# A change to a kernel

A Trainium2 kernel in Tile for eight cores. Each change is traced through the code before it is run; then its result is given, and at the end why.

## The reference

~~~python
import jax, jax.numpy as jnp
from jax import lax
import numpy as np
D_MODEL = 2048
BATCH = 1
SEQ = 512
DEPTH = 1
CHUNK = 64
Q_BLOCK = 128
HEAD_DIM = 128
N_HEADS = 4
BRANCH_W = N_HEADS * HEAD_DIM
N_BRANCH = 3
LEFT_CHUNKS = 8
BAND = (LEFT_CHUNKS + 1) * CHUNK
MAX_REL = 128
N_REL = 2 * MAX_REL + 1
QKVG_COLS = N_BRANCH * 4 * BRANCH_W
IN_COLS = QKVG_COLS + N_HEADS + N_BRANCH * D_MODEL
EPS = 1e-6
NEG = -1e30
kernel_name = "hybrid_fox_chunkrel_stickbreak_gated"
def rmsnorm(x, g):
    xf = x.astype(jnp.float32)
    y = xf * lax.rsqrt(jnp.mean(xf * xf, axis=-1, keepdims=True) + EPS)
    return (y * g.astype(jnp.float32)).astype(x.dtype)
def to_heads(t):
    b, s, _ = t.shape
    return t.reshape(b, s, N_HEADS, HEAD_DIM).transpose(0, 2, 1, 3)
def from_heads(o):
    b, h, s, d = o.shape
    return o.transpose(0, 2, 1, 3).reshape(b, s, h * d)
def to_blocks(t, size):
    b, h, s, d = t.shape
    return t.reshape(b, h, s // size, size, d).transpose(2, 0, 1, 3, 4)
def from_blocks(o):
    nb, b, h, size, d = o.shape
    return o.transpose(1, 2, 0, 3, 4).reshape(b, h, nb * size, d)
def forgetting_attention(q, k, v, f_logit):
    b, h, s, d = q.shape
    nb = s // Q_BLOCK
    scale = d ** -0.5
    log_f = jax.nn.log_sigmoid(f_logit.astype(jnp.float32))
    c = jnp.cumsum(log_f, axis=1).transpose(0, 2, 1)
    outs = []
    for i in range(nb):
        lo, hi = i * Q_BLOCK, (i + 1) * Q_BLOCK
        logits = jnp.einsum('bhqd,bhkd->bhqk', q[:, :, lo:hi], k[:, :, :hi]).astype(jnp.float32) * scale
        logits = logits + c[:, :, lo:hi, None] - c[:, :, None, :hi]
        mask = jnp.arange(hi)[None, :] <= jnp.arange(lo, hi)[:, None]
        logits = jnp.where(mask, logits, NEG)
        p = jax.nn.softmax(logits, axis=-1).astype(v.dtype)
        outs.append(jnp.einsum('bhqk,bhkd->bhqd', p, v[:, :, :hi]))
    return jnp.concatenate(outs, axis=2)
def chunked_relpos_attention(q, k, v, rel_bias):
    b, h, s, d = q.shape
    nc = s // CHUNK
    scale = d ** -0.5
    pad = LEFT_CHUNKS * CHUNK
    kp = jnp.pad(k, ((0, 0), (0, 0), (pad, 0), (0, 0)))
    vp = jnp.pad(v, ((0, 0), (0, 0), (pad, 0), (0, 0)))
    qi_pos = jnp.arange(CHUNK)
    band_pos = jnp.arange(BAND)
    rel = pad + qi_pos[:, None] - band_pos[None, :]
    idx = jnp.clip(rel, -MAX_REL, MAX_REL) + MAX_REL
    bias = rel_bias[:, idx].astype(jnp.float32)
    def chunk(args):
        qc, ci = args
        start = ci * CHUNK
        kb = lax.dynamic_slice_in_dim(kp, start, BAND, axis=2)
        vb = lax.dynamic_slice_in_dim(vp, start, BAND, axis=2)
        logits = jnp.einsum('bhqd,bhkd->bhqk', qc, kb).astype(jnp.float32) * scale + bias
        valid = (start - pad + band_pos) >= 0
        logits = jnp.where(valid, logits, NEG)
        p = jax.nn.softmax(logits, axis=-1).astype(v.dtype)
        return jnp.einsum('bhqk,bhkd->bhqd', p, vb)
    o = lax.map(chunk, (to_blocks(q, CHUNK), jnp.arange(nc)))
    return from_blocks(o)
def stick_breaking_attention(q, k, v):
    b, h, s, d = q.shape
    nb = s // Q_BLOCK
    scale = d ** -0.5
    ar = jnp.arange(Q_BLOCK)
    upper = (ar[:, None] >= ar[None, :]).astype(jnp.float32)
    hp = lax.Precision.HIGHEST
    outs = []
    for i in range(nb):
        nk = i + 1
        lo, hi = i * Q_BLOCK, nk * Q_BLOCK
        z = jnp.einsum('bhqd,bhkd->bhqk', q[:, :, lo:hi], k[:, :, :hi]).astype(jnp.float32) * scale
        mask = jnp.arange(hi)[None, :] < jnp.arange(lo, hi)[:, None]
        lk = jnp.where(mask, jax.nn.log_sigmoid(-z), 0.0).reshape(b, h, Q_BLOCK, nk, Q_BLOCK)
        r_in = jnp.einsum('bhqnk,kj->bhqnj', lk, upper, precision=hp)
        tot = r_in[..., 0]
        nbk = jnp.arange(nk)
        later_m = (nbk[:, None] > nbk[None, :]).astype(jnp.float32)
        later = jnp.einsum('bhqm,mn->bhqn', tot, later_m, precision=hp)
        r = (r_in + later[..., None]).reshape(b, h, Q_BLOCK, hi)
        a = jnp.where(mask, jnp.exp(z + r), 0.0).astype(v.dtype)
        outs.append(jnp.einsum('bhqk,bhkd->bhqd', a, v[:, :, :hi]))
    return jnp.concatenate(outs, axis=2)
def hybrid_layer(x, norm_g, w_in, b_f, b_gate, qk_norm_g, rel_bias, w_up, w_out):
    b, s, _ = x.shape
    hn = rmsnorm(x, norm_g)
    proj = jnp.einsum('bsd,dc->bsc', hn, w_in)
    br = proj[..., :QKVG_COLS].reshape(b, s, N_BRANCH, 4, BRANCH_W)
    f_logit = proj[..., QKVG_COLS:QKVG_COLS + N_HEADS] + b_f
    gates = jax.nn.sigmoid(proj[..., QKVG_COLS + N_HEADS:] + b_gate).reshape(b, s, N_BRANCH, D_MODEL)
    qa = rmsnorm(to_heads(br[:, :, 0, 0]), qk_norm_g[0])
    ka = rmsnorm(to_heads(br[:, :, 0, 1]), qk_norm_g[1])
    ya = forgetting_attention(qa, ka, to_heads(br[:, :, 0, 2]), f_logit)
    qb = rmsnorm(to_heads(br[:, :, 1, 0]), qk_norm_g[2])
    kb = rmsnorm(to_heads(br[:, :, 1, 1]), qk_norm_g[3])
    yb = chunked_relpos_attention(qb, kb, to_heads(br[:, :, 1, 2]), rel_bias)
    yc = stick_breaking_attention(to_heads(br[:, :, 2, 0]), to_heads(br[:, :, 2, 1]),
                                  to_heads(br[:, :, 2, 2]))
    ys = jnp.stack([from_heads(ya), from_heads(yb), from_heads(yc)], axis=2)
    ys = ys * jax.nn.silu(br[:, :, :, 3])
    up = jnp.einsum('bsnw,nwd->bsnd', ys, w_up)
    merged = jnp.sum(gates * up, axis=2)
    return x + jnp.einsum('bsd,de->bse', merged, w_out)
def setup_float32(seed: int = 0) -> dict:
    key = jax.random.key(0)
    ks = jax.random.split(key, 10)
    f32 = jnp.float32
    x = jax.random.normal(ks[0], (BATCH, SEQ, D_MODEL), f32)
    norm_g = 1.0 + 0.02 * jax.random.normal(ks[1], (DEPTH, D_MODEL), f32)
    w_in = jax.random.normal(ks[2], (DEPTH, D_MODEL, IN_COLS), f32) * D_MODEL ** -0.5
    b_f = 3.0 + 0.1 * jax.random.normal(ks[3], (DEPTH, N_HEADS), f32)
    b_gate = 0.02 * jax.random.normal(ks[4], (DEPTH, N_BRANCH * D_MODEL), f32)
    qk_norm_g = 1.0 + 0.02 * jax.random.normal(ks[5], (DEPTH, 4, HEAD_DIM), f32)
    rel_bias = 0.5 * jax.random.normal(ks[6], (DEPTH, N_HEADS, N_REL), f32)
    w_up = jax.random.normal(ks[7], (DEPTH, N_BRANCH, BRANCH_W, D_MODEL), f32) * BRANCH_W ** -0.5
    w_out = jax.random.normal(ks[8], (DEPTH, D_MODEL, D_MODEL), f32) * D_MODEL ** -0.5
    return {"x": x, "norm_g": norm_g, "w_in": w_in, "b_f": b_f, "b_gate": b_gate,
            "qk_norm_g": qk_norm_g, "rel_bias": rel_bias, "w_up": w_up, "w_out": w_out}
def reference_float32(x, norm_g, w_in, b_f, b_gate, qk_norm_g, rel_bias, w_up, w_out):
    for layer in range(DEPTH):
        x = hybrid_layer(x, norm_g[layer], w_in[layer], b_f[layer], b_gate[layer],
                         qk_norm_g[layer], rel_bias[layer], w_up[layer], w_out[layer])
    return x
_drawn_inputs = setup_float32
def setup_float32(seed=0):
    import zlib
    import numpy as np
    out = dict(_drawn_inputs(seed))
    spreads = {}
    factors = {'norm_g': 7.098, 'b_f': 22.229, 'b_gate': 8.0, 'qk_norm_g': 8.0, 'rel_bias': 3.167}
    for name, (base, spread) in spreads.items():
        noise = np.random.default_rng([zlib.crc32(name.encode()), seed]).standard_normal(out[name].shape)
        drawn = base * np.exp(spread * noise) if base else spread * noise
        out[name] = __import__('jax').numpy.asarray(drawn.astype(out[name].dtype))
    for name, factor in factors.items():
        out[name] = (out[name] * factor).astype(out[name].dtype)
    return out
def setup_inputs():
    return {k: jnp.asarray(v).astype(jnp.bfloat16) for k, v in setup_float32(0).items()}
def reference(**inputs):
    out = reference_float32(**{k: v.astype(jnp.float32) for k, v in inputs.items()})
    return jax.tree.map(lambda v: v.astype(jnp.bfloat16), out)
~~~

## The kernel

This version passes the check below.

~~~python
import numpy as np
import concourse.bass as bass
from concourse import mybir
from concourse.libnrt import (
    PhysicalAddress,
    get_dma_mask_from_physical,
    logical_to_physical_core_id,
)
from concourse.kernels.custom_comms.operand import DstId, remote_transfer
F32 = mybir.dt.float32
BF = mybir.dt.bfloat16
HF = mybir.dt.float16
ACT = mybir.ActivationFunctionType
OP = mybir.AluOpType
NEG = -1e30
G8 = [list(range(8))]
EPS = 1e-6
SCALE = 128.0 ** -0.5
def input_shard_spec():
    q = ("core_b", "hbm")
    return {
        "x": (None, "core_a", None),
        "b_f": (None, q),
        "rel_bias": (None, q, None),
        "w_up": (None, None, None, q),
        "w_out": (None, None, q),
    }
def _phys(arm, rank):
    base = arm.logical - arm.logical % 8
    return logical_to_physical_core_id(base + rank, arm.node_id_4, trn_type="TRN2")
def _engines(mask, taken, n):
    free = [e for e in range(16) if (mask & ~taken) >> e & 1][:n]
    assert len(free) == n, (hex(mask), hex(taken), n)
    return sum(1 << e for e in free)
def send(tc, name, dst_of, targets_of, src, per, n_in, dst_all, expected=3000):
    with tc.collective(replica_groups=G8, shared_outs=[dst_all], sems=1, stream=name) as cc:
        (recv,) = cc.sems
        for arm in tc.SwitchCoreId([mybir.EngineType.Pool], n=256):
            me = arm.logical % 8
            transfers, taken = [], 0
            for t in targets_of(me):
                pd = _phys(arm, t)
                m = _engines(get_dma_mask_from_physical(arm.pa.phys, pd), taken, per)
                taken |= m
                pa = PhysicalAddress.from_phys(pd)
                transfers.append(
                    remote_transfer(
                        dst_ids=[DstId(rid=pa.rid, pnc=pa.pnc)],
                        dma_engine_mask=m,
                        remote_sem=recv.sem,
                        src=src,
                        dst=dst_of(me, t),
                    )
                )
            cc.remote_dma_fused(transfers)
            if n_in(me):
                cc.wait_inc(recv, n_in(me), acquire=[dst_all], expected_ns=expected)
def kernel(tc, ins, outs):
    nc = tc.nc
    x, w_in = ins["x"], ins["w_in"]
    out = outs[0]
    table = np.zeros((2, 1), np.float32)
    table[0, 0] = NEG
    etab = nc.inline_tensor(table)
    text = nc.dram_tensor("text_ext", [1, 512], BF)
    with (
        tc.sbuf_pool(name="c", bufs=1) as cp,
        tc.sbuf_pool(name="s", bufs=2) as sp,
        tc.sbuf_pool(name="w", bufs=3) as wp,
        tc.psum_pool(name="mm", bufs=3) as pm,
        tc.psum_pool(name="lg", bufs=2) as plg,
        tc.psum_pool(name="tr", bufs=2) as ptr,
        tc.psum_pool(name="sm", bufs=1) as psm,
    ):
        pid = nc.sync.partition_id()
        hp = nc.sync.snap(pid % 4)
        he = nc.sync.snap(pid // 4)
        rel = [hp] + [nc.sync.snap((hp + i) % 4) for i in (1, 2, 3)]
        nc.scalar.preload_act_table_set("natural_log_exp_and_others")
        bulk = []
        def load(depth, **kw):
            d = nc.sync.dma_start(**kw)
            if len(bulk) >= depth:
                tc.add_manual_dep(
                    d.ins, bulk[-depth].ins.name,
                    mybir.DependencyInfo(mybir.DependencyClass.Sync, mybir.DependencyReason.DATA),
                    reason="bound the bytes queued on the DMA engines",
                )
            bulk.append(d)
        xt = cp.tile([128, 2, 2048], BF, name="xt", tag="xt")
        for tb in range(2):
            nc.sync.dma_start(out=xt[:, tb, :], in_=x[0, tb * 128:(tb + 1) * 128, :])
        rows = cp.tile([32, 128], BF, name="rows")
        nc.scalar.dma_start(out=rows[0:16, :], in_=ins["norm_g"][0].rearrange("(k p) -> k p", p=128))
        nc.scalar.dma_start(out=rows[16:20, :], in_=ins["qk_norm_g"][0])
        bg = ins["b_gate"][0].rearrange("(n q t p) -> q n t p", n=3, q=4, p=128)
        for n in range(3):
            nc.sync.dma_start(
                out=rows[20 + 4 * n:24 + 4 * n, :],
                in_=bg[bass.ds(hp, 1), n].rearrange("q t p -> (q t) p"),
            )
        em = cp.tile([128, 1], F32, name="em")
        nc.sync.dma_start(out=em[:], in_=etab[bass.ds(he, 1), :].broadcast_to([128, 1]))
        wv = w_in[0].rearrange("(k p) c -> p k c", p=128)
        wq = {}
        order = (2, 0, 1)
        wg = cp.tile([128, 3, 16, 512], BF, name="wg")
        wf = cp.tile([128, 16, 1], BF, name="wf")
        def load_gate(n):
            for k in range(0, 16, 4):
                load(3, out=wg[:, n, k:k + 4, :],
                     in_=wv[:, k:k + 4, bass.ds(hp * 512 + (6148 + n * 2048), 512)])
        for n in order:
            wq[n] = wp.tile([128, 16, 4, 128], BF, name=f"wq{n}", tag="w")
            src = wv[:, :, n * 2048:(n + 1) * 2048].rearrange("p k (c j) -> p k c j", c=4)
            step = 4 if n == 2 else 8
            for k in range(0, 16, step):
                for c in range(4):
                    load(5 if n == 2 else 3, out=wq[n][:, k:k + step, c, :],
                         in_=src[:, k:k + step, c, bass.ds(hp * 128, 128)])
            if n == 2:
                load_gate(2)
                nc.sync.dma_start(out=wf[:], in_=wv[:, :, bass.ds(hp + 6144, 1)], allow_slow_non_contiguous=True)
        load_gate(0)
        load_gate(1)
        bfb = cp.tile([128, 1], BF, name="bfb")
        nc.gpsimd.dma_start(out=bfb[:], in_=ins["b_f"][:, :].broadcast_to([128, 1]))
        tcb = cp.tile([128, 1], BF, name="tcb")
        rb = ins["rel_bias"]
        nc.gpsimd.dma_start(out=tcb[:], in_=rb[0, :, 256:257].broadcast_to([128, 1]))
        trow = cp.tile([1, 512], BF, name="trow")
        nc.gpsimd.memset(trow[:], 0.0)
        nc.gpsimd.dma_start(out=trow[:, 0:257], in_=rb[0, :, :])
        nc.gpsimd.tensor_scalar(trow[:, 257:512], trow[:, 257:512], trow[:, 256:257], None, OP.add)
        nc.gpsimd.dma_start(out=text[:, :], in_=trow[:])
        hank = cp.tile([128, 256], BF, name="hank")
        nc.gpsimd.dma_start(out=hank[:], in_=bass.AP(text, 1, [[1, 128], [1, 256]]))
        def eye(dt, name, anti=False):
            t = cp.tile([128, 128], dt, name=name)
            nc.gpsimd.memset(t[:], 0.0)
            nc.gpsimd.affine_select(
                out=t[:], in_=t[:], compare_op=OP.not_equal, fill=1.0,
                base=-127 if anti else 0, pattern=[[1 if anti else -1, 128]], channel_multiplier=1,
            )
            return t
        epsb = cp.tile([128, 1], F32, name="epsb")
        nc.vector.memset(epsb[:], EPS)
        idh, idb, ida = eye(HF, "idh"), eye(BF, "idb"), eye(BF, "ida", True)
        tri = cp.tile([128, 256], F32, name="tri")
        nc.gpsimd.memset(tri[:], 1.0)
        nc.gpsimd.affine_select(out=tri[:, 0:128], in_=tri[:, 0:128], compare_op=OP.is_ge, fill=0.0,
                                base=0, pattern=[[1, 128]], channel_multiplier=-1)
        ntri = cp.tile([128, 256], F32, name="ntri")
        nc.gpsimd.memset(ntri[:], -1.0)
        nc.gpsimd.affine_select(out=ntri[:, 128:256], in_=ntri[:, 128:256], compare_op=OP.is_gt, fill=0.0,
                                base=0, pattern=[[-1, 128]], channel_multiplier=1)
        dA = cp.tile([128, 128], F32, name="dA")
        nc.gpsimd.memset(dA[:], 0.0)
        nc.gpsimd.affine_select(out=dA[:], in_=dA[:], compare_op=OP.is_ge, fill=NEG,
                                base=0, pattern=[[-1, 128]], channel_multiplier=1)
        zero = cp.tile([128, 512], F32, name="zero")
        nc.gpsimd.memset(zero[:], 0.0)
        one = cp.tile([128, 128], F32, name="one")
        nc.gpsimd.memset(one[:], 1.0)
        bC = [cp.tile([128, 512], BF, name=f"bC{q}") for q in range(2)]
        for q in range(2):
            nc.gpsimd.tensor_scalar(bC[q][:, 0:256], zero[:, 0:256], em[:], None, OP.add)
            o = 256 + 128 * q
            if q:
                nc.gpsimd.memset(bC[q][:, 256:384], 0.0)
            nc.gpsimd.affine_select(out=bC[q][:, o:o + 128], in_=zero[:, 0:128], compare_op=OP.is_gt, fill=NEG,
                                    base=0, pattern=[[-1, 128]], channel_multiplier=1)
        ss = cp.tile([128, 2, 2], F32, name="ss")
        rr = cp.tile([128, 2], F32, name="rr")
        xn = cp.tile([128, 2, 2048], HF, name="xn", tag="xn")
        for tb in range(2):
            r = rr[:, tb:tb + 1]
            nc.scalar.activation(xn[:, tb, 0:1024], xt[:, tb, 0:1024], ACT.Square, accum_out=ss[:, tb, 0:1])
            nc.vector.tensor_tensor_reduce(xn[:, tb, 1024:2048], xt[:, tb, 1024:2048], xt[:, tb, 1024:2048], 1.0, 0.0,
                                           OP.mult, OP.add, ss[:, tb, 1:2])
            nc.vector.tensor_tensor(r, ss[:, tb, 0:1], ss[:, tb, 1:2], OP.add)
            nc.scalar.activation(r, r, ACT.Ln, bias=epsb[:], scale=1.0 / 2048)
            nc.scalar.activation(r, r, ACT.Exp, scale=-0.5)
            nc.vector.tensor_scalar(xn[:, tb, :], xt[:, tb, :], r, None, OP.mult)
        cols = cp.tile([128, 32], F32, name="cols")
        pt = ptr.tile([128, 32], BF, name="tr")
        nc.tensor.transpose(pt[:], rows[:], idb[0:32, 0:32])
        nc.vector.tensor_copy(cols[:], pt[:])
        qsc = cp.tile([128, 4], F32, name="qsc")
        nc.vector.tensor_copy(qsc[:], cols[:, 16:20])
        for j in (0, 2):
            nc.vector.tensor_scalar(qsc[:, j:j + 1], cols[:, 16 + j:17 + j], SCALE, None, OP.mult)
        hb = cp.tile([128, 12], F32, name="hb")
        nc.vector.tensor_scalar(hb[:], cols[:, 20:32], 0.5, None, OP.mult)
        hn = cp.tile([128, 16, 256], HF, name="hn")
        for k0 in (0, 8):
            for tb in range(2):
                pt = ptr.tile([128, 8, 128], HF, name="tr")
                for j in range(8):
                    nc.tensor.transpose(pt[:, j, :], xn[:, tb, (k0 + j) * 128:(k0 + j + 1) * 128], idh[:])
                dst = hn[:, k0:k0 + 8, tb * 128:(tb + 1) * 128]
                if k0 == 0 or tb == 0:
                    nc.vector.tensor_tensor(dst, pt[:], cols[:, k0:k0 + 8].unsqueeze(2).broadcast_to([128, 8, 128]), OP.mult)
                else:
                    for j in range(8):
                        nc.scalar.activation(dst[:, j, :], pt[:, j, :], ACT.Copy, scale=cols[:, k0 + j:k0 + j + 1])
        bB = [cp.tile([128, 512], BF, name=f"bB{q}") for q in range(2)]
        pt = ptr.tile([128, 2, 128], BF, name="tr")
        for j in range(2):
            nc.tensor.transpose(pt[:, j, :], hank[:, j * 128:(j + 1) * 128], ida[:])
        toep = cp.tile([128, 2, 128], F32, name="toep")
        nc.vector.tensor_copy(toep[:], pt[:])
        tcf = cp.tile([128, 1], F32, name="tcf")
        nc.gpsimd.tensor_tensor(tcf[:], tcb[:], em[:], OP.add)
        nc.gpsimd.tensor_scalar(bB[0][:, 0:128], zero[:, 0:128], tcf[:], None, OP.add)
        nc.gpsimd.tensor_scalar(bB[0][:, 128:256], toep[:, 1, :], em[:], None, OP.add)
        nc.gpsimd.tensor_scalar(bB[1][:, 0:256], zero[:, 0:256], tcf[:], None, OP.add)
        nc.gpsimd.tensor_copy(bB[1][:, 256:384], toep[:, 1, :])
        for q in range(2):
            o = 256 + 128 * q
            nc.gpsimd.tensor_copy(bB[q][:, o:o + 128], toep[:, 0, :])
            nc.gpsimd.memset(bB[q][0:64, o + 64:o + 128], NEG)
        qT = cp.tile([128, 3, 256], HF, name="qT")
        kvo = [cp.tile([128, 516], HF, name=f"kvo{n}") for n in range(3)]
        kvx = [cp.tile([128, 516], HF, name=f"kvx{n}") for n in range(3)]
        def kT(t):
            return t[:, 0:256]
        def vv(t):
            return t[:, 256:512].bitcast(BF).rearrange("p (b d) -> p b d", b=2)
        def spv(t):
            return t[:, 512:516].bitcast(F32)
        th = cp.tile([128, 3, 2, 4, 128], HF, name="th")
        def gates(n):
            for dt in range(4):
                ps = pm.tile([128, 512], F32, name="mm")
                for k in range(16):
                    nc.tensor.matmul(ps[:, 0:256], wg[:, n, k, dt * 128:(dt + 1) * 128], hn[:, k, :],
                                     start=(k == 0), stop=(k == 15))
                j = n * 4 + dt
                nc.scalar.activation(th[:, n, :, dt, :], ps[:, 0:256].rearrange("p (b s) -> p b s", b=2),
                                     ACT.Tanh, bias=hb[:, j:j + 1], scale=0.5)
        gr = cp.tile([128, 3, 2, 128], F32, name="gr")
        qk = cp.tile([128, 3, 2, 256], HF, name="qk")
        s8 = cp.tile([128, 3, 2, 2], F32, name="s8")
        jq = sp.tile([128, 128], BF, name="jq")
        for n in order:
            pss = []
            for tb in range(2):
                ps = pm.tile([128, 512], F32, name="mm")
                pss.append(ps)
            for k in range(16):
                for tb in range(2):
                    nc.tensor.matmul(pss[tb][:], hn[:, k, tb * 128:(tb + 1) * 128],
                                     wq[n][:, k].rearrange("p c j -> p (c j)"), start=(k == 0), stop=(k == 15))
            for tb in range(2):
                ps = pss[tb]
                if n == 2:
                    nc.vector.tensor_scalar(qk[:, n, tb, 0:128], ps[:, 0:128], SCALE, None, OP.mult)
                    nc.vector.tensor_copy(qk[:, n, tb, 128:256], ps[:, 128:256])
                else:
                    for c in range(2):
                        nc.scalar.activation(jq[:], ps[:, c * 128:(c + 1) * 128], ACT.Square,
                                             accum_out=s8[:, n, tb, c:c + 1])
                    sl = s8[:, n, tb, :]
                    nc.scalar.activation(sl, sl, ACT.Ln, bias=epsb[:], scale=1.0 / 128)
                    nc.scalar.activation(sl, sl, ACT.Exp, scale=-0.5)
                    for c in range(2):
                        nc.vector.tensor_scalar(qk[:, n, tb, c * 128:(c + 1) * 128], ps[:, c * 128:(c + 1) * 128],
                                                s8[:, n, tb, c:c + 1], None, OP.mult)
                nc.vector.tensor_copy(vv(kvo[n])[:, tb, :], ps[:, 256:384])
                nc.scalar.copy(gr[:, n, tb, :], ps[:, 384:512])
            pt = ptr.tile([128, 2, 2, 128], HF, name="tr")
            for c in range(2):
                for tb in range(2):
                    nc.tensor.transpose(pt[:, c, tb, :], qk[:, n, tb, c * 128:(c + 1) * 128], idh[:])
            if n == 2:
                nc.vector.tensor_copy(qT[:, n, :], pt[:, 0].rearrange("p b s -> p (b s)"))
                nc.vector.tensor_copy(kT(kvo[n]), pt[:, 1].rearrange("p b s -> p (b s)"))
            else:
                nc.vector.tensor_scalar(qT[:, n, :], pt[:, 0].rearrange("p b s -> p (b s)"), qsc[:, 2 * n:2 * n + 1], None, OP.mult)
                nc.vector.tensor_scalar(kT(kvo[n]), pt[:, 1].rearrange("p b s -> p (b s)"), qsc[:, 2 * n + 1:2 * n + 2], None, OP.mult)
            if n == 0:
                bff = cp.tile([128, 1], F32, name="bff")
                nc.vector.tensor_copy(bff[:], bfb[:])
                pf = psm.tile([128, 2], F32, name="sm")
                for tb in range(2):
                    for k in range(16):
                        nc.tensor.matmul(pf[:, tb:tb + 1], hn[:, k, tb * 128:(tb + 1) * 128], wf[:, k, :],
                                         start=(k == 0), stop=(k == 15))
                ff = sp.tile([128, 2], F32, name="ff")
                fa = sp.tile([128, 2], F32, name="fa")
                nc.vector.tensor_scalar(ff[:], pf[:], bff[:], None, OP.add)
                nc.scalar.activation(fa[:], ff[:], ACT.Abs)
                nc.scalar.activation(fa[:], fa[:], ACT.Exp, scale=-1.0)
                nc.scalar.activation(fa[:], fa[:], ACT.Ln, bias=1.0)
                nc.vector.tensor_scalar(ff[:], ff[:], -1.0, 0.0, OP.mult, OP.max)
                nc.vector.tensor_tensor(spv(kvo[0]), ff[:], fa[:], OP.add)
            w = 516 if n == 0 else 512
            send(tc, f"kv{n}", lambda me, t, n=n, w=w: kvx[n][:, 0:w], lambda me: [me ^ 4], kvo[n][:, 0:w], 8,
                 lambda me: 8, kvx[n][:, 0:w])
            if n == 2:
                gates(2)
        wu = wp.tile([128, 4, 3, 512], BF, name="wu", tag="w")
        wuv = ins["w_up"][0].rearrange("n (h p) c -> p h n c", p=128)
        for i in range(4):
            load(3, out=wu[:, i], in_=wuv[:, bass.ds(rel[i], 1)].rearrange("p h n c -> p (h n) c"))
        wo = wp.tile([128, 4, 4, 512], BF, name="wo", tag="w")
        wov = ins["w_out"][0].rearrange("(r t p) c -> p r t c", p=128, r=4)
        for i in range(4):
            load(3, out=wo[:, i], in_=wov[:, bass.ds(rel[i], 1)].rearrange("p r t c -> p (r t) c"))
        rcv = []
        for tb in range(2):
            rcv.append(cp.tile([128, 8, 512], BF, name=f"rcv{tb}", tag=("xt", "xn")[tb]))
            nc.gpsimd.memset(rcv[tb][:].rearrange("p r c -> p (r c)").bitcast(F32), 0.0)
        xr = cp.tile([128, 2, 512], BF, name="xr")
        nc.sync.dma_start(
            out=xr[:], in_=x[0].rearrange("(t p) c -> p t c", p=128)[:, :, bass.ds(hp * 512, 512)]
        )
        pc = plg.tile([128, 512], F32, name="lg")
        spb = cp.tile([128, 4, 128], F32, name="spb")
        for j in range(2):
            nc.vector.tensor_scalar(spb[:, j, :], one[:], spv(kvo[0])[:, j:j + 1], None, OP.mult)
            nc.vector.tensor_scalar(spb[:, 2 + j, :], one[:], spv(kvx[0])[:, j:j + 1], None, OP.mult)
        nc.tensor.matmul(pc[:, 256:512], spb[:, 0, :], tri[:], start=True, stop=False, skip_group_check=True)
        nc.tensor.matmul(pc[:, 384:512], spb[:, 1, :], tri[:, 0:128], start=False, stop=True, skip_group_check=True)
        nc.tensor.matmul(pc[:, 0:256], spb[:, 3, :], ntri[:], start=False, stop=False, skip_group_check=True)
        nc.tensor.matmul(pc[:, 0:128], spb[:, 2, :], ntri[:, 128:256], start=False, stop=True, skip_group_check=True)
        bA = [cp.tile([128, 512], F32, name=f"bA{q}") for q in range(2)]
        nc.vector.tensor_scalar(bA[0][:, 0:256], pc[:, 0:256], em[:], None, OP.add)
        nc.vector.tensor_tensor(bA[0][:, 256:384], pc[:, 256:384], dA[:], OP.add)
        nc.vector.tensor_copy(bA[1][:, 0:256], bA[0][:, 0:256])
        nc.vector.tensor_copy(bA[1][:, 256:384], pc[:, 256:384])
        nc.vector.tensor_tensor(bA[1][:, 384:512], pc[:, 384:512], dA[:], OP.add)
        ysT = cp.tile([128, 4, 3, 256], BF, name="ysT")
        yq = cp.tile([128, 3, 2, 128], BF, name="yq")
        for n in order:
            for q in range(2):
                nk = 384 + 128 * q
                lg = plg.tile([128, 512], F32, name="lg")
                lq = qT[:, n, q * 128:(q + 1) * 128]
                nc.tensor.matmul(lg[:, 0:256], lq, kT(kvx[n]), start=True, stop=True, skip_group_check=True)
                nc.tensor.matmul(lg[:, 256:nk], lq, kT(kvo[n])[:, 0:nk - 256], start=True, stop=True, skip_group_check=True)
                P = sp.tile([128, 512], HF, name="P")
                z = sp.tile([128, 512], F32, name="z")
                sc = sp.tile([128, 1], F32, name="sc")
                if n == 2:
                    a = sp.tile([128, 512], F32, name="a")
                    R = sp.tile([128, 512], F32, name="R")
                    nc.vector.tensor_tensor(z[:, 0:nk], lg[:, 0:nk], bC[q][:, 0:nk], OP.add)
                    nc.scalar.activation(a[:, 0:nk], z[:, 0:nk], ACT.Abs)
                    nc.scalar.activation(a[:, 0:nk], a[:, 0:nk], ACT.Exp, scale=-1.0)
                    nc.scalar.activation(a[:, 0:nk], a[:, 0:nk], ACT.Ln, bias=1.0)
                    nc.vector.scalar_tensor_tensor(a[:, 0:nk], z[:, 0:nk], 0.0, a[:, 0:nk], OP.max, OP.add)
                    nc.vector.tensor_tensor_scan(R[:, 0:nk][:, ::-1], a[:, 0:nk][:, ::-1], zero[:, 0:nk], 0.0, OP.add, OP.add)
                    nc.vector.tensor_tensor(z[:, 0:nk], z[:, 0:nk], R[:, 0:nk], OP.subtract)
                    nc.scalar.activation(P[:, 0:nk], z[:, 0:nk], ACT.Exp)
                else:
                    b = bA if n == 0 else bB
                    mx = sp.tile([128, 1], F32, name="mx")
                    sm = sp.tile([128, 1], F32, name="smt")
                    nc.vector.tensor_tensor_reduce(z[:, 0:nk], lg[:, 0:nk], b[q][:, 0:nk], 1.0, -3e38, OP.add, OP.max, mx[:])
                    nc.vector.tensor_scalar(mx[:], mx[:], -1.0, None, OP.mult)
                    nc.scalar.activation(P[:, 0:nk], z[:, 0:nk], ACT.Exp, bias=mx[:], accum_out=sm[:])
                    nc.vector.reciprocal(sc[:], sm[:])
                nb = nk // 128
                pt = ptr.tile([128, 4, 128], HF, name="tr")
                for j in range(nb):
                    nc.tensor.transpose(pt[:, j, :], P[:, j * 128:(j + 1) * 128], idh[:])
                PT = sp.tile([128, 4, 128], HF, name="PT")
                nc.vector.tensor_copy(PT[:, 0:nb, :], pt[:, 0:nb, :])
                po = psm.tile([128, 128], F32, name="sm")
                for j in range(nb):
                    v = vv(kvx[n])[:, j, :] if j < 2 else vv(kvo[n])[:, j - 2, :]
                    nc.tensor.matmul(po[:], PT[:, j, :], v, start=(j == 0), stop=(j == nb - 1))
                tg = sp.tile([128, 128], F32, name="tg")
                g = gr[:, n, q, :]
                nc.scalar.activation(tg[:], g, ACT.Tanh, scale=0.5)
                nc.vector.scalar_tensor_tensor(tg[:], tg[:], 1.0, g, OP.add, OP.mult)
                if n == 2:
                    nc.vector.tensor_tensor(yq[:, n, q, :], po[:], tg[:], OP.mult)
                else:
                    nc.vector.scalar_tensor_tensor(yq[:, n, q, :], po[:], sc[:], tg[:], OP.mult, OP.mult)
            pt = ptr.tile([128, 2, 128], BF, name="tr")
            for q in range(2):
                nc.tensor.transpose(pt[:, q, :], yq[:, n, q, :], idb[:])
            nc.vector.tensor_copy(ysT[:, 0, n, :], pt[:].rearrange("p b s -> p (b s)"))
        def group(me):
            return [me // 4 * 4 + (me + i) % 4 for i in (1, 2, 3)]
        send(tc, "ys", lambda me, t: ysT[:, (me - t) % 4], group, ysT[:, 0], 5, lambda me: 15, ysT[:, 1:4])
        gates(0)
        gates(1)
        mT = cp.tile([128, 2, 4, 4, 128], BF, name="mT")
        for tb in range(2):
            for dh in range(2):
                acc = sp.tile([128, 3, 2, 128], F32, name="acc")
                for n in range(3):
                    ps = pm.tile([128, 512], F32, name="mm")
                    pv = ps[:, 0:256].rearrange("p (b s) -> p b s", b=2)
                    for d in range(2):
                        dt = 2 * dh + d
                        for i in range(4):
                            nc.tensor.matmul(pv[:, d, :], wu[:, i, n, dt * 128:(dt + 1) * 128],
                                             ysT[:, i, n, tb * 128:(tb + 1) * 128], start=(i == 0), stop=(i == 3),
                                             skip_group_check=True)
                    nc.vector.scalar_tensor_tensor(acc[:, n], th[:, n, tb, 2 * dh:2 * dh + 2, :], 1.0, pv, OP.add, OP.mult)
                nc.vector.tensor_tensor(acc[:, 0], acc[:, 0], acc[:, 1], OP.add)
                nc.vector.tensor_tensor(mT[:, tb, 0, 2 * dh:2 * dh + 2, :], acc[:, 0], acc[:, 2], OP.add)
            send(tc, f"mg{tb}", lambda me, t, tb=tb: mT[:, tb, (me - t) % 4], group, mT[:, tb, 0], 5,
                 lambda me: 15, mT[:, tb, 1:4])
        ob = cp.tile([128, 2, 512], BF, name="ob")
        for tb in range(2):
            ps = pm.tile([128, 512], F32, name="mm")
            for i in range(4):
                for dt in range(4):
                    nc.tensor.matmul(ps[:], mT[:, tb, i, dt, :], wo[:, i, dt, :],
                                     start=(i == 0 and dt == 0), stop=(i == 3 and dt == 3))
            nc.vector.scalar_tensor_tensor(ob[:, tb, :], ps[:], 0.25, xr[:, tb, :], OP.mult, OP.add)
            send(tc, f"out{tb}", lambda me, t, tb=tb: rcv[tb][:, me], lambda me: [0], ob[:, tb, :], 8,
                 lambda me: 64 if me == 0 else 0, rcv[tb][:])
            for e in range(2):
                eng = nc.sync if e == 0 else nc.scalar
                eng.dma_start(
                    out=out[0, e * 256 + tb * 128:e * 256 + (tb + 1) * 128, :].rearrange("p (r c) -> p r c", r=4),
                    in_=rcv[tb][:, e * 4:(e + 1) * 4, :],
                )
~~~

## The check

Each version is built for the chip and then run in the instruction-level simulator with its race detector on. The run must end, and the outputs must be finite and agree with the reference within bounds. A version can fail by a data race, a semaphore race, a deadlock, NaN or inf, wrong values, a read of memory that it has not written, or a refusal by the build. The simulator fills memory that was never written with NaN and refuses most reads of bytes that still belong to an earlier tile. Tile gives a tile its slot at its first write; tiles of one tag take their slots in the order in which the code first writes them, while other ready work may be reordered; a deadlock over slots is found when the kernel is built.

## Change 1, to the kernel above

~~~diff
--- before.py
+++ after.py
@@ -59,8 +59,7 @@
     nc = tc.nc
     x, w_in = ins["x"], ins["w_in"]
     out = outs[0]
-    table = np.zeros((2, 1), np.float32)
-    table[0, 0] = NEG
+    table = np.array([[NEG, -NEG], [0.0, 1.0]], np.float32)
     etab = nc.inline_tensor(table)
     text = nc.dram_tensor("text_ext", [1, 512], BF)
     with (
@@ -76,7 +75,7 @@
         hp = nc.sync.snap(pid % 4)
         he = nc.sync.snap(pid // 4)
         rel = [hp] + [nc.sync.snap((hp + i) % 4) for i in (1, 2, 3)]
-        nc.scalar.preload_act_table_set("natural_log_exp_and_others")
+        nc.scalar.preload_act_table_set("exp_and_others")
         bulk = []
         def load(depth, **kw):
             d = nc.sync.dma_start(**kw)
@@ -99,8 +98,8 @@
                 out=rows[20 + 4 * n:24 + 4 * n, :],
                 in_=bg[bass.ds(hp, 1), n].rearrange("q t p -> (q t) p"),
             )
-        em = cp.tile([128, 1], F32, name="em")
-        nc.sync.dma_start(out=em[:], in_=etab[bass.ds(he, 1), :].broadcast_to([128, 1]))
+        em = cp.tile([128, 2], F32, name="em")
+        nc.sync.dma_start(out=em[:], in_=etab[bass.ds(he, 1), :].broadcast_to([128, 2]))
         wv = w_in[0].rearrange("(k p) c -> p k c", p=128)
         wq = {}
         order = (2, 0, 1)
@@ -143,8 +142,8 @@
                 base=-127 if anti else 0, pattern=[[1 if anti else -1, 128]], channel_multiplier=1,
             )
             return t
-        epsb = cp.tile([128, 1], F32, name="epsb")
-        nc.vector.memset(epsb[:], EPS)
+        mhalf = cp.tile([128, 2], F32, name="mhalf")
+        nc.vector.memset(mhalf[:], -0.5)
         idh, idb, ida = eye(HF, "idh"), eye(BF, "idb"), eye(BF, "ida", True)
         tri = cp.tile([128, 256], F32, name="tri")
         nc.gpsimd.memset(tri[:], 1.0)
@@ -158,17 +157,16 @@
         nc.gpsimd.memset(dA[:], 0.0)
         nc.gpsimd.affine_select(out=dA[:], in_=dA[:], compare_op=OP.is_ge, fill=NEG,
                                 base=0, pattern=[[-1, 128]], channel_multiplier=1)
-        zero = cp.tile([128, 512], F32, name="zero")
+        zero = cp.tile([128, 512], BF, name="zero")
         nc.gpsimd.memset(zero[:], 0.0)
         one = cp.tile([128, 128], F32, name="one")
         nc.gpsimd.memset(one[:], 1.0)
-        bC = [cp.tile([128, 512], BF, name=f"bC{q}") for q in range(2)]
+        iC = [cp.tile([128, 512], BF, name=f"iC{q}") for q in range(2)]
         for q in range(2):
-            nc.gpsimd.tensor_scalar(bC[q][:, 0:256], zero[:, 0:256], em[:], None, OP.add)
+            nc.gpsimd.memset(iC[q][:], 1.0)
+            nc.gpsimd.tensor_scalar(iC[q][:, 0:256], iC[q][:, 0:256], em[:, 1:2], None, OP.mult)
             o = 256 + 128 * q
-            if q:
-                nc.gpsimd.memset(bC[q][:, 256:384], 0.0)
-            nc.gpsimd.affine_select(out=bC[q][:, o:o + 128], in_=zero[:, 0:128], compare_op=OP.is_gt, fill=NEG,
+            nc.gpsimd.affine_select(out=iC[q][:, o:o + 128], in_=iC[q][:, o:o + 128], compare_op=OP.is_gt, fill=-NEG,
                                     base=0, pattern=[[-1, 128]], channel_multiplier=1)
         ss = cp.tile([128, 2, 2], F32, name="ss")
         rr = cp.tile([128, 2], F32, name="rr")
@@ -179,8 +177,8 @@
             nc.vector.tensor_tensor_reduce(xn[:, tb, 1024:2048], xt[:, tb, 1024:2048], xt[:, tb, 1024:2048], 1.0, 0.0,
                                            OP.mult, OP.add, ss[:, tb, 1:2])
             nc.vector.tensor_tensor(r, ss[:, tb, 0:1], ss[:, tb, 1:2], OP.add)
-            nc.scalar.activation(r, r, ACT.Ln, bias=epsb[:], scale=1.0 / 2048)
-            nc.scalar.activation(r, r, ACT.Exp, scale=-0.5)
+            nc.gpsimd.tensor_scalar(r, r, 1.0 / 2048, EPS, OP.mult, OP.add)
+            nc.gpsimd.tensor_tensor(r, r, mhalf[:, 0:1], OP.pow)
             nc.vector.tensor_scalar(xn[:, tb, :], xt[:, tb, :], r, None, OP.mult)
         cols = cp.tile([128, 32], F32, name="cols")
         pt = ptr.tile([128, 32], BF, name="tr")
@@ -211,9 +209,9 @@
         toep = cp.tile([128, 2, 128], F32, name="toep")
         nc.vector.tensor_copy(toep[:], pt[:])
         tcf = cp.tile([128, 1], F32, name="tcf")
-        nc.gpsimd.tensor_tensor(tcf[:], tcb[:], em[:], OP.add)
+        nc.gpsimd.tensor_tensor(tcf[:], tcb[:], em[:, 0:1], OP.add)
         nc.gpsimd.tensor_scalar(bB[0][:, 0:128], zero[:, 0:128], tcf[:], None, OP.add)
-        nc.gpsimd.tensor_scalar(bB[0][:, 128:256], toep[:, 1, :], em[:], None, OP.add)
+        nc.gpsimd.tensor_scalar(bB[0][:, 128:256], toep[:, 1, :], em[:, 0:1], None, OP.add)
         nc.gpsimd.tensor_scalar(bB[1][:, 0:256], zero[:, 0:256], tcf[:], None, OP.add)
         nc.gpsimd.tensor_copy(bB[1][:, 256:384], toep[:, 1, :])
         for q in range(2):
@@ -239,6 +237,22 @@
                 j = n * 4 + dt
                 nc.scalar.activation(th[:, n, :, dt, :], ps[:, 0:256].rearrange("p (b s) -> p b s", b=2),
                                      ACT.Tanh, bias=hb[:, j:j + 1], scale=0.5)
+        def forget():
+            bff = cp.tile([128, 1], F32, name="bff")
+            nc.vector.tensor_copy(bff[:], bfb[:])
+            pf = psm.tile([128, 2], F32, name="sm")
+            for tb in range(2):
+                for k in range(16):
+                    nc.tensor.matmul(pf[:, tb:tb + 1], hn[:, k, tb * 128:(tb + 1) * 128], wf[:, k, :],
+                                     start=(k == 0), stop=(k == 15))
+            ff = sp.tile([128, 2], F32, name="ff")
+            fa = sp.tile([128, 2], F32, name="fa")
+            nc.vector.tensor_scalar(ff[:], pf[:], bff[:], None, OP.add)
+            nc.scalar.activation(fa[:], ff[:], ACT.Abs)
+            nc.scalar.activation(fa[:], fa[:], ACT.Exp, scale=-1.0)
+            nc.scalar.activation(fa[:], fa[:], ACT.Ln, bias=1.0)
+            nc.vector.tensor_scalar(ff[:], ff[:], -1.0, 0.0, OP.mult, OP.max)
+            nc.vector.tensor_tensor(spv(kvo[0]), ff[:], fa[:], OP.add)
         gr = cp.tile([128, 3, 2, 128], F32, name="gr")
         qk = cp.tile([128, 3, 2, 256], HF, name="qk")
         s8 = cp.tile([128, 3, 2, 2], F32, name="s8")
@@ -262,8 +276,8 @@
                         nc.scalar.activation(jq[:], ps[:, c * 128:(c + 1) * 128], ACT.Square,
                                              accum_out=s8[:, n, tb, c:c + 1])
                     sl = s8[:, n, tb, :]
-                    nc.scalar.activation(sl, sl, ACT.Ln, bias=epsb[:], scale=1.0 / 128)
-                    nc.scalar.activation(sl, sl, ACT.Exp, scale=-0.5)
+                    nc.gpsimd.tensor_scalar(sl, sl, 1.0 / 128, EPS, OP.mult, OP.add)
+                    nc.gpsimd.tensor_tensor(sl, sl, mhalf[:], OP.pow)
                     for c in range(2):
                         nc.vector.tensor_scalar(qk[:, n, tb, c * 128:(c + 1) * 128], ps[:, c * 128:(c + 1) * 128],
                                                 s8[:, n, tb, c:c + 1], None, OP.mult)
@@ -279,26 +293,11 @@
             else:
                 nc.vector.tensor_scalar(qT[:, n, :], pt[:, 0].rearrange("p b s -> p (b s)"), qsc[:, 2 * n:2 * n + 1], None, OP.mult)
                 nc.vector.tensor_scalar(kT(kvo[n]), pt[:, 1].rearrange("p b s -> p (b s)"), qsc[:, 2 * n + 1:2 * n + 2], None, OP.mult)
-            if n == 0:
-                bff = cp.tile([128, 1], F32, name="bff")
-                nc.vector.tensor_copy(bff[:], bfb[:])
-                pf = psm.tile([128, 2], F32, name="sm")
-                for tb in range(2):
-                    for k in range(16):
-                        nc.tensor.matmul(pf[:, tb:tb + 1], hn[:, k, tb * 128:(tb + 1) * 128], wf[:, k, :],
-                                         start=(k == 0), stop=(k == 15))
-                ff = sp.tile([128, 2], F32, name="ff")
-                fa = sp.tile([128, 2], F32, name="fa")
-                nc.vector.tensor_scalar(ff[:], pf[:], bff[:], None, OP.add)
-                nc.scalar.activation(fa[:], ff[:], ACT.Abs)
-                nc.scalar.activation(fa[:], fa[:], ACT.Exp, scale=-1.0)
-                nc.scalar.activation(fa[:], fa[:], ACT.Ln, bias=1.0)
-                nc.vector.tensor_scalar(ff[:], ff[:], -1.0, 0.0, OP.mult, OP.max)
-                nc.vector.tensor_tensor(spv(kvo[0]), ff[:], fa[:], OP.add)
             w = 516 if n == 0 else 512
             send(tc, f"kv{n}", lambda me, t, n=n, w=w: kvx[n][:, 0:w], lambda me: [me ^ 4], kvo[n][:, 0:w], 8,
                  lambda me: 8, kvx[n][:, 0:w])
             if n == 2:
+                forget()
                 gates(2)
         wu = wp.tile([128, 4, 3, 512], BF, name="wu", tag="w")
         wuv = ins["w_up"][0].rearrange("n (h p) c -> p h n c", p=128)
@@ -326,7 +325,7 @@
         nc.tensor.matmul(pc[:, 0:256], spb[:, 3, :], ntri[:], start=False, stop=False, skip_group_check=True)
         nc.tensor.matmul(pc[:, 0:128], spb[:, 2, :], ntri[:, 128:256], start=False, stop=True, skip_group_check=True)
         bA = [cp.tile([128, 512], F32, name=f"bA{q}") for q in range(2)]
-        nc.vector.tensor_scalar(bA[0][:, 0:256], pc[:, 0:256], em[:], None, OP.add)
+        nc.vector.tensor_scalar(bA[0][:, 0:256], pc[:, 0:256], em[:, 0:1], None, OP.add)
         nc.vector.tensor_tensor(bA[0][:, 256:384], pc[:, 256:384], dA[:], OP.add)
         nc.vector.tensor_copy(bA[1][:, 0:256], bA[0][:, 0:256])
         nc.vector.tensor_copy(bA[1][:, 256:384], pc[:, 256:384])
@@ -344,16 +343,15 @@
                 z = sp.tile([128, 512], F32, name="z")
                 sc = sp.tile([128, 1], F32, name="sc")
                 if n == 2:
-                    a = sp.tile([128, 512], F32, name="a")
-                    R = sp.tile([128, 512], F32, name="R")
-                    nc.vector.tensor_tensor(z[:, 0:nk], lg[:, 0:nk], bC[q][:, 0:nk], OP.add)
-                    nc.scalar.activation(a[:, 0:nk], z[:, 0:nk], ACT.Abs)
-                    nc.scalar.activation(a[:, 0:nk], a[:, 0:nk], ACT.Exp, scale=-1.0)
-                    nc.scalar.activation(a[:, 0:nk], a[:, 0:nk], ACT.Ln, bias=1.0)
-                    nc.vector.scalar_tensor_tensor(a[:, 0:nk], z[:, 0:nk], 0.0, a[:, 0:nk], OP.max, OP.add)
-                    nc.vector.tensor_tensor_scan(R[:, 0:nk][:, ::-1], a[:, 0:nk][:, ::-1], zero[:, 0:nk], 0.0, OP.add, OP.add)
-                    nc.vector.tensor_tensor(z[:, 0:nk], z[:, 0:nk], R[:, 0:nk], OP.subtract)
-                    nc.scalar.activation(P[:, 0:nk], z[:, 0:nk], ACT.Exp)
+                    t = sp.tile([128, 512], F32, name="t")
+                    R = sp.tile([128, 516], F32, name="R")
+                    nc.gpsimd.memset(R[:, nk:nk + 1], 1.0)
+                    nc.scalar.activation(z[:, 0:nk], lg[:, 0:nk], ACT.Exp, scale=-1.0)
+                    nc.vector.scalar_tensor_tensor(z[:, 0:nk], z[:, 0:nk], 1.0, iC[q][:, 0:nk], OP.add, OP.mult)
+                    nc.vector.reciprocal(z[:, 0:nk], z[:, 0:nk])
+                    nc.vector.tensor_scalar(t[:, 0:nk], z[:, 0:nk], -1.0, 1.0, OP.mult, OP.add)
+                    nc.vector.tensor_tensor_scan(R[:, 0:nk][:, ::-1], t[:, 0:nk][:, ::-1], zero[:, 0:nk], 1.0, OP.mult, OP.add)
+                    nc.vector.tensor_tensor(P[:, 0:nk], z[:, 0:nk], R[:, 1:nk + 1], OP.mult)
                 else:
                     b = bA if n == 0 else bB
                     mx = sp.tile([128, 1], F32, name="mx")
~~~

### Trace

1. The hunks in order:
 - `table` becomes 2x2, with rows `[NEG, -NEG]` and `[0.0, 1.0]`.
 - The preloaded activation set becomes `exp_and_others`.
 - `em` becomes [128,2] F32.
 - `epsb` is replaced by `mhalf` [128,2] F32, filled with -0.5.
 - `zero` becomes BF. `bC` is replaced by a multiplier mask `iC`, two [128,512] BF tiles.
 - The x-norm Ln/Exp pair becomes a GpSimd `tensor_scalar` and `OP.pow` on `r`.
 - Uses of `em[:]` become `em[:, 0:1]`.
 - The forget-gate block becomes `forget()`, called in the n == 2 trip after send kv2. It touches PSUM tag `sm`, tags `ff` and `fa`, and the last four halves of `kvo[0]`.
 - The q/k norm uses GpSimd pow on `s8`.
 - The stick-breaking branch is rewritten with `t`, `R` [128,516], Exp, reciprocal and a product scan.

2. `em`: `etab[bass.ds(he, 1), :].broadcast_to([128, 2])` takes one row of two floats. Cores with he = 0 get (-1e30, 1e30); cores with he = 1 get (0, 1). Column 0 holds the values of the old single column. `tcf`, `bB[0][:, 128:256]` and `bA[0][:, 0:256]` all read `em[:, 0:1]`, so the additive masks keep their values.

3. Activation tables: does Ln in `forget()` miss the preloaded set? The Trainium skill (ScalarE: Activation LUTs) says that a back-end pass puts a load before every activation that needs one. Exp, Tanh and Abs are in the new set. Ln costs a switch, not a value.

4. `iC`, q = 0: o = 256 and the tile is filled with 1.0. Columns 0:256 are multiplied by 1e30 or 1, and 1e30 lies within bf16's range. The select on 256:384 keeps 1 where p - j > 0 and otherwise fills 1e30. With nk = 384, columns 384:512 are unused. For q = 1, o = 384 and columns 256:384 stay 1 from the full memset, so the old `if q` memset is not needed. The strict mask `j < p` matches the reference. Every column read is written.

5. Norm by pow: `r` becomes (sum/2048 + EPS)^-0.5, which is the same rsqrt. All operands are in SBUF, so GpSimd is not asked to reach PSUM. The shapes are [128,1] against `mhalf[:, 0:1]`, and [128,2] for `sl` against `mhalf[:]`. `nc.vector.memset(mhalf[:], -0.5)` precedes both, and Tile orders the cross-engine reads. The Trainium skill does not say whether GpSimd accepts pow in `tensor_tensor`. Nothing printed shows a refusal, so some doubt remains there.

6. `zero` in BF: it still feeds `bB` through `tensor_scalar` with fp32 scalars, and the scan as the additive operand. Vector converts bf16 streams to fp32, and zero is exact. No PSUM write of a narrow type arises.

7. `forget()`: who writes its inputs? `hn` is finished before the loop, `wf` is loaded within the n == 2 load trip, and `bfb` is loaded earlier. `kvo[0]` is allocated before the function is called. The write `spv(kvo[0])` now comes before the n = 0 send of `kvo[0][:, 0:516]`; the other columns are written in the n = 0 trip, also before that send. On `sm`, the single slot is first written by `pf` and later by the `po` tiles, the same relative order as before. `pf` is released by `nc.vector.tensor_scalar(ff[:], pf[:], ...)`, which depends on none of the later `po` tiles. No slot cycle forms. The two columns of `pf` share a bank, but each group finishes before the next begins, so the second `start` clears bits only and leaves column 0's data.

8. Space: `a` and the old `R` took 2 x 2048 bytes per buffer. `t` and the new `R` take 2048 + 2064, the latter padded to 2080, so two buffers grow by 64 bytes in all. `zero` shrinks by 1024 bytes, so the total falls.

9. New scan, q = 0, nk = 384: `R[:, 384:385]` is set to 1. The reversed scan starts at column 383 with state 1: R[383] = t[383], then R[j] = t[j]·R[j+1], down to R[0]. `P[j] = z[j]·R[j+1]` reads columns 1..384, all written. For q = 1 the extra cell is column 512, inside 516. Algebraically exp(lg + sum of log_sigmoid(-lg) from j on) = sigmoid(lg_j) times the product of (1 - sigmoid) over later keys, so the formula is right. A masked z of about 1e-30 gives t = 1 and P = 0 in HF.

10. Precision of `t = 1 - z`: for lg = 20, t becomes 0 instead of 2e-9. That is an absolute error near 1e-7 at most per factor, on weights bounded by 1. It does not reach a bf16 output tolerance.

11. Range of the new Exp: `nc.scalar.activation(z[:, 0:nk], lg[:, 0:nk], ACT.Exp, scale=-1.0)` has no abs, max or clamp ahead of it. Can -lg exceed fp32's exp limit, about 88.7? Branch 2 has no q/k norm; its q is only multiplied by SCALE. The inputs scale `norm_g` by 7.098, so the elements of hn have spread about 7.1. `w_in` has spread 2048^-0.5, so q and k elements have spread about 7.1. Then lg, a sum of 128 products times 128^-0.5, has spread about 7.1 · 7.1 = 50.

12. The limit of -88.7 is therefore about 1.76 spreads out, reached by roughly 4% of the entries. A row of 384 or 512 entries holds more than ten such values, in every head. Scores beyond -200 occur in a full set. exp(200) is not representable in fp32, so `z` receives +inf. Columns masked by `iC` are not spared: Exp runs before the mask. On top of that, for masked entries `(z + 1) * 1e30` passes 3.4e38 once lg is below about -19.6, so more infinities arise in the `scalar_tensor_tensor`.

13. Does the infinity stay internal? `inf + 1 = inf`, `inf * iC = inf` with iC nonzero, and a reciprocal of inf should be 0. Then t = 1 and P = 0, the right limit, and no 0·inf appears since R is at most 1. The final output could thus be finite and close. The infinity is nevertheless written to SBUF tile `z` on every schedule and read by Vector instructions. The removed sequence used Abs and then Exp of -|z|, which never exceeds 1, with a mask of finite -1e30, so it created none.

14. Other overflow sites: the Exp in `forget()` takes -|x|, and the softmax Exp subtracts the maximum; both stay at or below 1. `t` and the scan stay within [0, 1].

15. Weighing: masks, moves, slots, the send order and the algebra all close. The certain event is +inf out of the unclamped Exp for about one score in twenty-five, on every core. It counts as inf on the way even though the reciprocal would swallow it. The alternative is a pass, if only outputs are inspected for finiteness; pow on GpSimd is a smaller risk of refusal. The forecast is failure by a non-finite intermediate.

Verdict before the run: it produces NaN or inf (chance of passing: 33 in 100).

### Result

The version produced NaN or inf.

~~~text
concourse.bass_interp.WorkerFailure: Worker process crashed during simulation: 2 (exit code 1), 4 (exit code 1), 8 (exit code 1)
Worker 2 raised bass_rust.NonfiniteError: dt.float32@lg_2198_set:[[512, 128], [1, 384]]_acted has 2078 nonfinite elements, 4.227701822916666%
(The other workers' errors are in this exception's `raised`, and on stderr.)
~~~

## Trying a fix

Steps 11 and 12: the message's lg tile, read as 128 by 384, has 2078 of 49152 results nonfinite after Exp, 4.23 percent. A repair must bound -lg before Exp and also keep exp times the `iC` fill finite, on both mask paths.

~~~diff
--- before.py
+++ after.py
@@ -60,5 +60,5 @@
     x, w_in = ins["x"], ins["w_in"]
     out = outs[0]
-    table = np.array([[NEG, -NEG], [0.0, 1.0]], np.float32)
+    table = np.array([[NEG, 1e18], [0.0, 1.0]], np.float32)
     etab = nc.inline_tensor(table)
     text = nc.dram_tensor("text_ext", [1, 512], BF)
@@ -167,5 +167,5 @@
             nc.gpsimd.tensor_scalar(iC[q][:, 0:256], iC[q][:, 0:256], em[:, 1:2], None, OP.mult)
             o = 256 + 128 * q
-            nc.gpsimd.affine_select(out=iC[q][:, o:o + 128], in_=iC[q][:, o:o + 128], compare_op=OP.is_gt, fill=-NEG,
+            nc.gpsimd.affine_select(out=iC[q][:, o:o + 128], in_=iC[q][:, o:o + 128], compare_op=OP.is_gt, fill=1e18,
                                     base=0, pattern=[[-1, 128]], channel_multiplier=1)
         ss = cp.tile([128, 2, 2], F32, name="ss")
@@ -347,5 +347,6 @@
                     R = sp.tile([128, 516], F32, name="R")
                     nc.gpsimd.memset(R[:, nk:nk + 1], 1.0)
-                    nc.scalar.activation(z[:, 0:nk], lg[:, 0:nk], ACT.Exp, scale=-1.0)
+                    nc.vector.tensor_scalar(z[:, 0:nk], lg[:, 0:nk], -40.0, None, OP.max)
+                    nc.scalar.activation(z[:, 0:nk], z[:, 0:nk], ACT.Exp, scale=-1.0)
                     nc.vector.scalar_tensor_tensor(z[:, 0:nk], z[:, 0:nk], 1.0, iC[q][:, 0:nk], OP.add, OP.mult)
                     nc.vector.reciprocal(z[:, 0:nk], z[:, 0:nk])
~~~

Exp now stays below 2.4e17 and its masked product below 2.4e35. Clamped weights are at most 4.3e-18 and masked ones 1e-18, both zero in fp16, while their stick factors round to 1. No space is added. The remaining risk is a fault later in the run that the crash hid, such as in the product scan or the moved forget block; the printed code shows none. Chance of passing: 88 in 100.

The patched version passed the check.

The run confirms that the bounded argument and the smaller masks pass the check; the patched version was not run on a chip. The patch cures the fault. It adds a Vector pass over the scores and floors sigmoids near 4e-18. No run tested the 1e18 masks alone. "must bound -lg before Exp" is too strong: Exp of -|lg|, as the passing kernel took it, stays finite without a limit on -lg.

## Why change 1 failed

The rule that decides the case is the message's: a nonfinite activation result stops the run, whatever later instructions would make of it. The fp32 limit is arithmetic. The passing kernel took Abs first, then Exp with scale -1.0, so that Exp stayed at or below 1.

By IEEE arithmetic the limit in step 13 is right; no run here shows how the chip's reciprocal treats inf. On a chip, likely nothing is harmed and only the checker objects.

The trace in hindsight. Steps 11 and 12 decided it. Their estimate of roughly 4 percent agrees with the share in the message.

Step 15's "on every core" rests on the arithmetic of steps 11 and 12; the message's first lines name workers 2, 4 and 8 only.

The second overflow, in step 12's masked product, was not reported by any run. By arithmetic the clamp at -40 alone would not have removed it: 2.4e17 times 1e30 exceeds fp32, so with that clamp the smaller masks are needed to keep the product finite. No run shows whether the check would stop there. The patched version keeps GpSimd pow, `t = 1 - z` and the `exp_and_others` preload, so for the build and the check the doubt in step 5 is settled, step 10's judgement of the precision held, and step 3's table switch did no harm.

To carry over. When a stable form built on exp(-|z|) is replaced by exp(-z), bound the argument from the input scales and the missing norms before trusting that a later reciprocal absorbs the overflow, because the check stops at a nonfinite activation result.
